# A change to a kernel

A Trainium2 kernel in Tile. Each change is traced through the code before it is run; then its result is given, and at the end why.

## The inputs

From the reference program:

~~~python
D_MODEL = 1024
BATCH = 1
SEQ = 512
DEPTH = 2
D_MIX = D_MODEL
CONV_DIM = D_MIX // 2
CONV_GROUPS = 8
CONV_WIDTH = 31
GLA_HEADS = 4
GLA_VAL_DIM = D_MIX // 2
GLA_HEAD_V = GLA_VAL_DIM // GLA_HEADS
GLA_KEY_DIM = GLA_VAL_DIM // 2
GLA_HEAD_K = GLA_KEY_DIM // GLA_HEADS
GATE_RANK = 16
GATE_TAU = 16.0
GLA_CHUNK = 64
IN_COLS = 2 * CONV_DIM + 2 * GLA_KEY_DIM + 2 * GLA_VAL_DIM + GATE_RANK
MEM_LEN = 256
X_HEADS = 4
X_HEAD_DIM = D_MODEL // X_HEADS
D_FF = int(math.ceil(8 * D_MODEL / 3 / 256) * 256)
DEEPNORM_ALPHA = (2 * DEPTH) ** 0.25
DEEPNORM_BETA = (8 * DEPTH) ** -0.25
LN_EPS = 1e-5
kernel_name = "hybrid_conv_gla_deepnorm_trunk"
_drawn_inputs = setup_inputs
def setup_inputs(seed: int = 0) -> dict:
    key = jax.random.key(seed)
    ks = jax.random.split(key, 24)
    nrm = lambda k, shape, scale: jax.random.normal(k, shape, jnp.float32) * scale
    gain = lambda k, shape: 1.0 + nrm(k, shape, 0.02)
    L = DEPTH
    return {
        "x": nrm(ks[0], (BATCH, SEQ, D_MODEL), 1.0),
        "mem": nrm(ks[1], (BATCH, MEM_LEN, D_MODEL), 1.0),
        "ln0_g": gain(ks[2], (D_MODEL,)),
        "ln0_b": nrm(ks[3], (D_MODEL,), 0.02),
        "w_in": nrm(ks[4], (L, D_MODEL, IN_COLS), D_MODEL ** -0.5),
        "w_a2": nrm(ks[5], (L, GATE_RANK, GLA_KEY_DIM), GATE_RANK ** -0.5),
        "b_a": nrm(ks[6], (L, GLA_KEY_DIM), 0.01),
        "conv_w": nrm(ks[7], (L, CONV_WIDTH, CONV_DIM), CONV_WIDTH ** -0.5),
        "conv_b": nrm(ks[8], (L, CONV_DIM), 0.02),
        "conv_ln_g": gain(ks[9], (L, CONV_DIM)),
        "conv_ln_b": nrm(ks[10], (L, CONV_DIM), 0.02),
        "gla_norm_g": gain(ks[11], (L, GLA_HEAD_V)),
        "w_mix_out": nrm(ks[12], (L, D_MIX, D_MODEL), DEEPNORM_BETA * D_MIX ** -0.5),
        "ln1_g": gain(ks[13], (L, D_MODEL)),
        "ln1_b": nrm(ks[14], (L, D_MODEL), 0.02),
        "w_xq": nrm(ks[15], (L, D_MODEL, D_MODEL), D_MODEL ** -0.5),
        "w_xkv": jnp.concatenate([
            nrm(ks[16], (L, D_MODEL, D_MODEL), D_MODEL ** -0.5),
            nrm(jax.random.fold_in(ks[16], 1), (L, D_MODEL, D_MODEL), DEEPNORM_BETA * D_MODEL ** -0.5)], axis=-1),
        "w_xo": nrm(ks[17], (L, D_MODEL, D_MODEL), DEEPNORM_BETA * D_MODEL ** -0.5),
        "ln2_g": gain(ks[18], (L, D_MODEL)),
        "ln2_b": nrm(ks[19], (L, D_MODEL), 0.02),
        "w_ffn_in": nrm(ks[20], (L, D_MODEL, 2 * D_FF), D_MODEL ** -0.5),
        "w_ffn_out": nrm(ks[21], (L, D_FF, D_MODEL), DEEPNORM_BETA * D_FF ** -0.5),
        "ln3_g": gain(ks[22], (L, D_MODEL)),
        "ln3_b": nrm(ks[23], (L, D_MODEL), 0.02),
    }
def setup_inputs(seed=0):
    import zlib
    import numpy as np
    out = dict(_drawn_inputs(seed))
    spreads = {}
    factors = {'b_a': 8.0, 'conv_b': 6.678, 'conv_ln_g': 24.45, 'conv_ln_b': 24.628, 'gla_norm_g': 21.96}
    for name, (base, spread) in spreads.items():
        noise = np.random.default_rng([zlib.crc32(name.encode()), seed]).standard_normal(out[name].shape)
        drawn = base * np.exp(spread * noise) if base else spread * noise
        out[name] = __import__('jax').numpy.asarray(drawn.astype(out[name].dtype))
    for name, factor in factors.items():
        out[name] = (out[name] * factor).astype(out[name].dtype)
    return out
~~~

## The kernel

This version passes the check below. Parts that the changes do not touch are left out, as marked.

~~~python
from contextlib import ExitStack, nullcontext
import numpy as np
import concourse.bacc as _bacc
import concourse.bass as bass
import concourse.tile as _tile
from concourse import mybir
from concourse._compat import with_exitstack
from concourse.bass_utils import run_bass_kernel_spmd
from concourse.masks import make_identity
F32 = mybir.dt.float32
F32R = mybir.dt.float32r
I32 = mybir.dt.int32
U8 = mybir.dt.uint8
AF = mybir.ActivationFunctionType
ALU = mybir.AluOpType
AX = mybir.AxisListType
P = 128
T = 512
D = 1024
L = 2
NT = T // P
NK = D // P
CD = 512
CW = 31
DFF = 2816
MEM = 256
CH = 64
RANK = 16
NCH = T // CH
XH = 4
ALPHA = (2 * L) ** 0.25
EPS = 1e-5
TAU = 16.0
QSCALE = 0.125
XSCALE = 1.0 / 16.0
RING = 4
NBLK = 15
RAW = 4
TMP = 4
EVB = 6
HP = 1500
NR = CW + 5
VS = (256.0 / 3.0) ** 2
BANKS = {"acc": 4, "tr": 2, "cv": 2}
@with_exitstack
def trunk(ctx: ExitStack, tc, a, out):
    nc = tc.nc
    PE, ACT, DVE, POOL = nc.tensor, nc.scalar, nc.vector, nc.gpsimd
    const = ctx.enter_context(tc.tile_pool(name="const", bufs=1))
    lay = ctx.enter_context(tc.tile_pool(name="lay", bufs=1))
    small = ctx.enter_context(tc.tile_pool(name="small", bufs=4))
    tmp = ctx.enter_context(tc.tile_pool(name="tmp", bufs=TMP))
    evp = ctx.enter_context(tc.tile_pool(name="evp", bufs=EVB))
    stage = ctx.enter_context(tc.tile_pool(name="stage", bufs=RAW))
    quad = ctx.enter_context(tc.tile_pool(name="quad", bufs=4))
    ring = ctx.enter_context(tc.tile_pool(name="ring", bufs=RING))
    blk = ctx.enter_context(tc.tile_pool(name="blk", bufs=NBLK))
    dram = ctx.enter_context(tc.tile_pool(name="dram", bufs=1, space=bass.MemoryType.DRAM))
    psum = ctx.enter_context(tc.tile_pool(name="psum", bufs=2, space=bass.MemoryType.PSUM))
    def f(ap):
        return ap.bitcast(F32)
    def bank(name, tag="acc"):
        return psum.tile([P, 512], F32, tag=tag, name=name, bufs=BANKS[tag])
    def block(shape, dt, name):
        return blk.tile(shape, dt, tag="b", name=name)
    def quarter(shape, name):
        return quad.tile(shape, F32, tag="s", name=name)
    ident = const.tile([P, P], F32, name="ident")
    make_identity(nc, ident)
    causal = const.tile([P, CH], U8, name="causal")
    causal_f = tmp.tile([P, T], F32, tag="t", name="causal_f")[:, :CH]
# ... lines 72 to 78 left out
    reset = const.tile([P, T], F32, name="reset")
    DVE.memset(reset, 1.0)
    DVE.memset(reset[:, 0::CH], 0.0)
    junk = const.tile([P, D], U8, name="junk")
    spin_ps = psum.tile([P, 512], F32, tag="cv", name="spin", bufs=BANKS["cv"])
    def spin(n):
        for _ in range(n):
            PE.matmul(spin_ps[:, :P], reset[:, :P], reset[:, :P], start=True, stop=True)
    spin(10)
    h = [const.tile([P, D], F32, name=f"h{i}") for i in range(NT)]
    def split(hi, lo, src, eng=DVE):
        ins = ACT.activation(hi, src, AF.Copy)
        eng.tensor_sub(lo, src, f(hi))
        return ins
    wlo = [[POOL, DVE], 0]
    def wlo_engines(*engs):
        wlo[0], wlo[1] = engs, 0
    def wlo_next():
        e = wlo[0][wlo[1] % len(wlo[0])]
        wlo[1] += 1
        return e
    def new_hT(name):
        return [[block([P, 4, T], F32R, f"hT{j}{i}_{name}") for i in range(2)] for j in range(2)]
    def mov_hT(hT):
        return lambda kt: (hT[0][kt // 4][:, kt % 4, :], hT[1][kt // 4][:, kt % 4, :])
    aside = []
    behind_act = []
    lo_end = [None]
    def behind(load):
        if aside:
            with tc.issue_after(load.ins):
                aside.pop(0)()
    def wchunk(src, nk, ncol, name, resident=False, fine=False, after=None):
        raw = stage.tile([P, 1024], F32, tag="raw", name=f"raw_{name}")
        rv = raw.rearrange("p (k c) -> p k c", k=nk)
        sv = src.rearrange("(k p) c -> p k c", p=P)
        if fine:
            for k in range(nk):
                nc.sync.dma_start(rv[:, k, :], sv[:, k, :])
        else:
            behind(nc.sync.dma_start(rv, sv))
        if resident:
            w = block([P, 2, 1024], F32R, f"w_{name}")
        else:
            w = ring.tile([P, 2, 1024], F32R, tag="w", name=f"w_{name}")
        eng, step = wlo_next(), 512 if fine else 1024
        for c0 in range(0, 1024, step):
            s = slice(c0, c0 + step)
            hold = behind_act.pop(0) if behind_act else None
            with tc.issue_after(hold.ins) if hold is not None else nullcontext():
                ACT.activation(w[:, 0, s], raw[:, s], AF.Copy)
            with tc.issue_after(after.ins) if after is not None else nullcontext():
                lo_end[0] = eng.tensor_sub(w[:, 1, s], raw[:, s], f(w[:, 0, s]))
        return (
            w[:, 0, :].rearrange("p (k c) -> p k c", k=nk),
            w[:, 1, :].rearrange("p (k c) -> p k c", k=nk),
        )
    def mm3(o, lh, ll, rh, rl, start, stop):
        PE.matmul(o, lh, rh, start=start, stop=False)
        PE.matmul(o, lh, rl, start=False, stop=False)
        return PE.matmul(o, ll, rh, start=False, stop=stop)
    def rstd_of(v, n, name):
        y = small.tile([P, n], F32, tag=f"ny{n}", name=f"y_{name}")
        t = small.tile([P, n], F32, tag=f"nt{n}", name=f"t_{name}")
        s = small.tile([P, n], F32, tag=f"ns{n}", name=f"s_{name}")
        DVE.tensor_scalar(y.bitcast(I32), v.bitcast(I32), -0.5, 1597463007.0 - 2.0 ** 31, ALU.mult, ALU.add)
        def vyy():
            if n > 1:
                DVE.tensor_mul(t, y, v)
                DVE.tensor_mul(t, t, y)
            else:
                DVE.tensor_scalar(t, y, v, y, ALU.mult, ALU.mult)
        def step(o, x, c, z):
            if n > 1:
                DVE.scalar_tensor_tensor(o, x, c, z, ALU.add, ALU.mult)
            else:
                DVE.tensor_scalar(o, x, c, z, ALU.add, ALU.mult)
        vyy()
        step(y, t, -3.0, y)
        vyy()
        step(s, t, -40.0 / 3.0, t)
        step(y, s, 80.0, y)
        return y
    def bcast_row(dst, src_row, n, q):
        q.dma_start(dst, src_row.unsqueeze(0).to_broadcast([P, n]))
    def load_gb(g, b, name, q=nc.sync):
        gb = block([P, 2, D], F32, f"gb_{name}")
        bcast_row(gb[:, 0, :], g, D, q)
        bcast_row(gb[:, 1, :], b, D, q)
        return gb
    def ln_stats(tt, name, n=2):
        return small.tile([P, n, 6], F32, tag=f"st{n}", name=f"st_{name}{tt}")
    def layer_norm(tt, sums, gb, name, hT=None, store=None):
        ht = h[tt]
        nm = small.tile([P, 1], F32, tag="nm", name=f"nm_{name}{tt}")
        v = small.tile([P, 1], F32, tag="v", name=f"v_{name}{tt}")
# ... lines 175 to 178 left out
        else:
            mv = small.tile([P, 2], F32, tag="mv", name=f"mv_{name}{tt}")
# ... lines 181 to 188 left out
        for i in range(2):
            for c0 in range(i * 512, (i + 1) * 512, 256 if tail else 512):
                s = slice(c0, c0 + (256 if tail else 512))
                DVE.scalar_tensor_tensor(ht[:, s], ht[:, s], y, gb[:, 1, s], ALU.mult, ALU.add)
                if store is not None:
                    (nc.scalar if c0 % 512 else nc.sync).dma_start(store[:, s], ht[:, s])
            if hT is None:
                continue
            pt = bank(f"lt_{name}{tt}_{i}", tag="tr")
# ... lines 198 to 203 left out
                continue
            ts_ = slice(tt * P, (tt + 1) * P)
            split(hT[0][i][:, :, ts_], hT[1][i][:, :, ts_], pv)
    def proj_feat(w, mov, specs, name, n=T, halves=False):
        work = []
        for si, (c0, ncol, evac) in enumerate(specs):
            kk = 1024 // ncol
            wcs = [wchunk(w[ci * kk * P:(ci + 1) * kk * P, c0:c0 + ncol], kk, ncol, f"{name}{si}{ci}")
                   for ci in range(NK // kk)]
            banks = [bank(f"pp_{name}{si}{m}") for m in range(ncol // P)]
            work.append((kk, wcs, banks, evac))
        parts = [(0, n // 2), (n // 2, n)] if halves else [(0, n)]
        for t0, t1 in parts:
            for kk, wcs, banks, evac in work:
                for ci, (wh, wl) in enumerate(wcs):
                    for m, bk in enumerate(banks):
                        ms = slice(m * P, (m + 1) * P)
                        for k in range(kk):
                            kt = ci * kk + k
                            mh, ml = mov(kt)
                            mm3(bk[:, t0:t1], wh[:, k, ms], wl[:, k, ms], mh[:, t0:t1],
                                ml[:, t0:t1], kt == 0, kt == NK - 1)
                if t1 == n:
                    with tc.high_priority(offset=HP):
                        for m, bk in enumerate(banks):
                            evac(m, bk[:, :n])
    def proj_tok(w, mov, c0, evac, name, groups=((0, 1), (2, 3)), after=None, pause=False):
        wcs = []
        def chunk(ci):
            wcs.append(wchunk(w[ci * 2 * P:(ci + 1) * 2 * P, c0:c0 + 512], 2, 512, f"{name}{ci}",
                              after=after if ci else None))
        for ci in range(3 if pause else 4):
            chunk(ci)
        for grp in groups:
            banks = {tt: bank(f"pt_{name}_{tt}") for tt in grp}
            for ci in range(4):
                if pause and ci == 3:
                    yield
                    chunk(3)
                    yield
                wh, wl = wcs[ci]
                for tt in grp:
                    tsl = slice(tt * P, (tt + 1) * P)
                    for k in range(2):
                        kt = ci * 2 + k
                        mh, ml = mov(kt)
                        mm3(banks[tt], mh[:, tsl], ml[:, tsl], wh[:, k, :], wl[:, k, :],
                            kt == 0, kt == NK - 1)
            with tc.high_priority(offset=HP):
                for tt in grp:
                    evac(tt, banks[tt])
            yield
    def run(gen):
        for _ in gen:
            pass
    def out_chunk(w, k, name, resident, after=None):
        return wchunk(w[k * P:(k + 1) * P, :], 1, D, f"{name}{k}", resident=resident, after=after)
    def out_proj(w, stat, name, scale, norm=None, fin=False, wcs=()):
        nk = len(stat)
        wcs = list(wcs)
        wcs += [out_chunk(w, k, name, k >= RING) for k in range(len(wcs), nk)]
        for tt in range(NT):
# ... lines 266 to 277 left out
            if norm is not None:
                st = ln_stats(tt, name, D // sw) if last else \
                    small.tile([P, 2], F32, tag="sums", name=f"sums_{name}{tt}")
# ... lines 281 to 288 left out
    def add_into(dst, src):
        POOL.dma_start(dst, src, accum_op=ALU.add, max_dma_last_dim=4096)
    class Quads:
        def __init__(self, name):
            self.name = name
            self.b = {(i, t): block([P, 2, 4, 256], F32R, f"B{i}{t}_{name}") for t in range(2) for i in range(2)}
            self.raw = {n: quarter([P, 4, 256], f"q{n}_{name}") for n in ("11", "21", "12")}
            self.d = {n: block([P, 2, 4, 256], F32R, f"{n}_{name}") for n in ("T3", "T1", "T2", "T4")}
            self.late = []
        def split_t(self, n, src, s, neg=False):
            hi, lo = self.d[n][:, 0, :, s], self.d[n][:, 1, :, s]
            if neg:
                ACT.activation(hi, src, AF.Copy, scale=-1.0)
                DVE.scalar_tensor_tensor(lo, src, -1.0, f(hi), ALU.mult, ALU.subtract)
            else:
                split(hi, lo, src)
# ... lines 305 to 318 left out
                def rest():
                    DVE.tensor_sub(r21, r11, r21)
                    self.split_t("T3", r12, s)
                    self.split_t("T2", r11, s, neg=True)
                    self.split_t("T4", r21, s)
                self.late.append(rest)
        def combine(self):
            for rest in self.late:
                rest()
            self.t = [self.d[n] for n in ("T3", "T1", "T2", "T4")]
    def load_quarter(w, kh, c0, name, raw=None):
        if raw is None:
            raw = stage.tile([P, 1024], F32, tag="raw", name=f"raw_{name}")
        nc.sync.dma_start(raw.rearrange("p (k c) -> p k c", k=4),
                          w[kh * 512:(kh + 1) * 512, c0:c0 + 256].rearrange("(k p) c -> p k c", p=P))
        return raw
    def split_quarter(raw, name):
        w = ring.tile([P, 2, 4, 256], F32R, tag="w", name=f"w_{name}")
        flat = w.rearrange("p j k c -> p j (k c)")
        split(flat[:, 0], flat[:, 1], raw)
        return w
    def swiglu_plain(w, q, j, dest, name):
# ... lines 341 to 352 left out
        with tc.high_priority(offset=HP):
            sg, uu = ([tmp.tile([P, T], F32, tag="t", name=f"{s}{j}{m}_{name}") for m in range(2)] for s in ("sg", "uu"))
# ... lines 355 to 360 left out
        def __init__(self, j0, nj, name):
            self.j0 = j0
            self.t = [[block([P, 4, T], F32R, f"p{j}{i}_{name}") for i in range(2)] for j in range(0, nj, 4)]
            self.stat = [(self.t[i // 4][0][:, i % 4, :], self.t[i // 4][1][:, i % 4, :]) for i in range(nj)]
        def second(self, j, sg, uu):
            pass
        def first(self, j, sg, uu):
            for m in range(2):
                split(*self.stat[j - self.j0 + m], sg[m])
    class PairQuads:
        PLACE = {"11": (0, 4, 6, 10), "21": (1, 5, 7, 11), "22": (2, 3, 8, 9)}
        SUMS = {"T1": 0, "T2": 1, "T4": 2, "T3": 3}
        def __init__(self, j0, name):
            self.j0 = j0
            self.t = [block([P, 2, 4, 256], F32R, f"pT{i}_{name}") for i in range(4)]
            self.b = [block([P, 2, 4, 256], F32R, f"pB{i}_{name}") for i in range(3)]
        def get(self, n, i):
            if n in self.SUMS:
                t, e = self.t[i], self.SUMS[n]
            else:
                e = self.PLACE[n][i]
                t, e = self.b[e // 4], e % 4
            return t[:, 0, e, :], t[:, 1, e, :]
        def second(self, j, sg, uu):
            i = (j - self.j0) // 2
            t3 = uu[1][:, 256:]
            DVE.tensor_sub(t3, sg[1][:, 256:], sg[0][:, 256:])
            split(*self.get("T3", i), t3)
            split(*self.get("22", i), sg[1][:, 256:])
        def first(self, j, sg, uu):
            i = (j - self.j0) // 2
            for m, n in enumerate(("11", "21")):
                split(*self.get(n, i), sg[m][:, :256])
            t1, t2, t4 = uu[0][:, :256], uu[0][:, 256:], uu[1][:, :256]
            DVE.tensor_sub(t1, sg[0][:, :256], sg[0][:, 256:])
            DVE.scalar_tensor_tensor(t2, t1, -1.0, sg[1][:, 256:], ALU.mult, ALU.subtract)
            DVE.scalar_tensor_tensor(t4, t2, -1.0, sg[1][:, :256], ALU.mult, ALU.subtract)
            split(self.t[i][:, 0, 0:2, :].rearrange("p e c -> p (e c)"),
                  self.t[i][:, 1, 0:2, :].rearrange("p e c -> p (e c)"), uu[0])
            split(*self.get("T4", i), t4)
    def quarter_of(w, c, k, u):
        v = w.rearrange("(q two p) c -> two p q c", two=2, p=P)
        return v[k][:, 2 * u:2 * u + 2, c * 512:(c + 1) * 512]
    def weight_sums(w, name):
        s = {n: [dram.tile([P, 2, 512], F32, tag=f"{n}{u}_{name}", name=f"{n}{u}_{name}") for u in range(2)]
             for n in ("S1", "S2", "S3", "S4")}
        def step(n, at, plus, u):
            nc.sync.dma_start(s[n][u], quarter_of(w, *at, u))
            add_into(s[n][u], s[plus][u] if plus in s else quarter_of(w, *plus, u))
        for n, at, plus in (("S3", (0, 0), (1, 0)), ("S2", (1, 1), "S3"), ("S1", (1, 0), (1, 1)), ("S4", (0, 1), "S2")):
            for u in range(2):
                aside.append(lambda n=n, at=at, plus=plus, u=u: step(n, at, plus, u))
        return s
    def out_proj_seven(w, sums, pq, name, scale):
        A = {"11": (0, 0), "12": (0, 1), "22": (1, 1)}
        def operand(n, u):
            raw = stage.tile([P, 1024], F32, tag="raw", name=f"raw_{n}{u}_{name}")
            src = sums[n][u] if n in sums else quarter_of(w, *A[n], u)
            nc.sync.dma_start(raw.rearrange("p (k c) -> p k c", k=2), src)
            wt = ring.tile([P, 2, 1024], F32R, tag="w", name=f"w_{n}{u}_{name}")
            split(wt[:, 0, :], wt[:, 1, :], raw)
            return wt
# ... lines 423 to 426 left out
        for n, b, g in plan:
            if g not in banks:
                banks[g] = [bank(f"fo{g}{i}_{name}", tag=tags[g]) for i in range(2)]
            ws[n] = [operand(n, u) for u in range(2)]
        def add(t, c, g, i):
            tt, cs = t * 2 + i, slice(c * 512, (c + 1) * 512)
            k = scale if (tt, c) not in seen else 1.0
            seen.add((tt, c))
            with tc.high_priority(offset=HP):
                DVE.scalar_tensor_tensor(h[tt][:, cs], h[tt][:, cs], k, banks[g][i], ALU.mult,
                                         ALU.subtract if c else ALU.add)
# ... lines 438 to 459 left out
    def swiglu_seven(w, q, j, dest, name):
# ... lines 461 to 479 left out
        def product(wq, b, banks, start, stop):
            for m in range(2):
                ms = slice(m * P, (m + 1) * P)
                for k in range(4):
                    wh, wl, bh, bl = wq[:, 0, k, ms], wq[:, 1, k, ms], b[:, 0, k, :], b[:, 1, k, :]
                    o = banks[m][:, :256]
                    PE.matmul(o, wh, bh, start=start and k == 0, stop=False, skip_group_check=True)
                    PE.matmul(o, wh, bl, start=False, stop=False, skip_group_check=True)
                    PE.matmul(o, wl, bh, start=False, stop=stop and k == 3, skip_group_check=True)
        def banks_of(s, tag):
            return [bank(n(f"{s}{m}"), tag=tag) for m in range(2)]
        def two(pool, cols, tag, s):
            return [pool.tile([P, cols], F32, tag=tag, name=n(f"{s}{m}")) for m in range(2)]
        def copies(s):
            x = two(evp, 256, "e", s)
            for m in range(2):
                ACT.activation(x[m], X[m][:, lo], AF.Copy)
            return x
        lo, hi = slice(0, 256), slice(256, 512)
        X = banks_of("fx", "acc")
        product(w1, q.b[0, 0], X, True, False)
        with tc.high_priority(offset=HP):
            x = copies("x")
        W = banks_of("fw", "cv")
        product(w7, t3, W, True, False)
        product(w6, t2, X, False, False)
        with tc.high_priority(offset=HP):
            u2 = copies("u2")
        Y = banks_of("fy", "tr")
        product(w2, q.b[1, 0], Y, True, True)
        with tc.high_priority(offset=HP):
# ... lines 511 to 515 left out
        with tc.high_priority(offset=HP):
# ... lines 517 to 522 left out
        with tc.high_priority(offset=HP):
# ... lines 524 to 530 left out
        with tc.high_priority(offset=HP):
# ... lines 532 to 537 left out
    mdram = [dram.tile([P, NK, MEM], F32, tag=f"mT{j}", name=f"mT{j}_dram") for j in range(2)]
    def mem_views(mT):
        return lambda kt: (mT[0][:, kt, :], mT[1][:, kt, :])
    def mem_again(l):
        mT = [block([P, NK, MEM], F32R, f"mT{j}_{l}") for j in range(2)]
        for j in range(2):
            POOL.dma_start(mT[j], mdram[j])
        return mem_views(mT)
    def mem_T(name):
        mT = [block([P, NK, MEM], F32R, f"mT{j}_{name}") for j in range(2)]
        mraws = block([P, 2, D], F32, f"mem_{name}")
        def load(mt, i):
            cs = slice(i * 512, i * 512 + 512)
            nc.sync.dma_start(mraws[:, mt, cs], a["mem"][0, mt * P:(mt + 1) * P, cs])
        def turn(mt, i):
            pt = bank(f"mt{mt}{i}_{name}", tag="tr")
            for k in range(4):
                last = PE.transpose(pt[:, k * P:(k + 1) * P], mraws[:, mt, (i * 4 + k) * P:(i * 4 + k + 1) * P], ident)
            ks, ms_ = slice(i * 4, i * 4 + 4), slice(mt * P, (mt + 1) * P)
            return last, split(mT[0][:, ks, ms_], mT[1][:, ks, ms_], pt.rearrange("p (k t) -> p k t", k=4))
        return mT, load, turn
    def new_K(l):
        return [block([P, NK, MEM], F32R, f"KT{j}_{l}") for j in range(2)]
    def mem_K(l, mT, KT, pr):
        proj_feat(a["w_xkv"][l], mT,
                  [(pr * 256, 256, lambda m, ps: split(KT[0][:, pr * 2 + m, :], KT[1][:, pr * 2 + m, :], ps))],
                  f"xk{pr}_{l}", n=MEM)
    def new_V(l):
        return [block([P, 2, D], F32R, f"V{j}_{l}") for j in range(2)]
    def mem_V(l, mT, V, c, **kw):
        cs = slice(c * 512, (c + 1) * 512)
        return proj_tok(a["w_xkv"][l], mT, D + c * 512,
                     lambda mt, ps: split(V[0][:, mt, cs], V[1][:, mt, cs], ps), f"xv{c}_{l}", groups=((0, 1),), **kw)
    def load_x(*tts):
        for tt in tts:
            nc.sync.dma_start(h[tt], a["x"][0, tt * P:(tt + 1) * P, :])
    mT_tiles, mem_load, mem_turn = mem_T("0")
    mT = mem_views(mT_tiles)
    lnrow = tmp.tile([P, T], F32, tag="t", name="lnrow")[:2 * NK, :P]
    V = new_V(0)
    wlo_engines(DVE)
    def first_V():
        w = a["w_xkv"][0]
        banks = [bank(f"pt_xv_first_{mt}") for mt in range(2)]
        wcs = []
        def chunk(ci, hold):
            fine = ci < 2
            behind_act.extend([hold] * (2 if fine else 1))
            wcs.append(wchunk(w[ci * 2 * P:(ci + 1) * 2 * P, D:D + 512], 2, 512, f"xv_first{ci}", fine=fine))
        def work(ci, mt):
            for k in range(2):
                kt = ci * 2 + k
                mh, ml = mT(kt)
                s = slice(mt * P, (mt + 1) * P)
                end = mm3(banks[mt], mh[:, s], ml[:, s], wcs[ci][0][:, k, :], wcs[ci][1][:, k, :], kt == 0, kt == NK - 1)
            return end
        def turn_after(end, *quarter):
            with tc.issue_after(end.ins):
                return mem_turn(*quarter)[1]
        mem_load(0, 0)
        turned, copied = mem_turn(0, 0)
        with tc.issue_after(turned.ins):
            spin(5)
        chunk(0, copied)
        mem_load(1, 0)
        copied = turn_after(work(0, 0), 1, 0)
        chunk(1, copied)
        mem_load(0, 1)
        copied = turn_after(work(1, 0), 0, 1)
        chunk(2, copied)
        mem_load(1, 1)
        copied = turn_after(work(0, 1), 1, 1)
        chunk(3, copied)
        for ci, mt in ((1, 1), (2, 0), (2, 1), (3, 0), (3, 1)):
            end = work(ci, mt)
        def evict():
            for mt in range(2):
                split(V[0][:, mt, :512], V[1][:, mt, :512], banks[mt])
        return end, lo_end[0], evict
    V0_end, lo0_end, V0_evict = first_V()
    load_x(0, 1, 2, 3)
    nc.sync.dma_start(lnrow[0:NK, :], a["ln0_g"].rearrange("(k p) -> k p", p=P))
    nc.sync.dma_start(lnrow[NK:2 * NK, :], a["ln0_b"].rearrange("(k p) -> k p", p=P))
    KT = new_K(0)
    hT = new_hT("ln0")
    with tc.high_priority(offset=HP):
        mv0 = const.tile([P, NT, 2], F32, name="mv0")
        v0 = const.tile([P, NT], F32, name="v0")
        b0 = const.tile([P, NT], F32, name="b0")
        for tt in range(NT):
            st = ln_stats(tt, "ln0")
            with tc.issue_after(lo0_end.ins):
                for i in range(2):
                    DVE.bn_stats(st[:, i, :], h[tt][:, i * 512:(i + 1) * 512])
            DVE.bn_aggr(mv0[:, tt, :], st)
        DVE.tensor_scalar(v0, mv0[:, :, 1], EPS, VS, ALU.add, ALU.mult)
        y0 = rstd_of(v0, NT, "ln0")
        chain_end = DVE.scalar_tensor_tensor(b0, mv0[:, :, 0], -1.0, y0, ALU.mult, ALU.mult)
    with tc.issue_after(chain_end.ins):
        V0_evict()
    V1 = mem_V(0, mT, V, 1, after=chain_end, pause=True)
    with tc.issue_after(V0_end.ins):
        next(V1)
    pl = bank("lncol_ps", tag="tr")
    with tc.issue_after(V0_end.ins):
        PE.transpose(pl[:, :2 * NK], lnrow, ident[:2 * NK, :2 * NK])
    lncol = const.tile([P, 2 * NK], F32, name="lncol")
    with tc.issue_after(chain_end.ins):
        DVE.tensor_copy(lncol, pl[:, :2 * NK])
    with tc.high_priority(offset=HP):
        for tt in range(NT):
            normed = ACT.activation(h[tt], h[tt], AF.Identity, scale=y0[:, tt:tt + 1], bias=b0[:, tt:tt + 1])
        with tc.issue_after(normed.ins):
            next(V1)
        for k in range(NK):
            pt = bank(f"lt_ln0_{k}", tag=("tr", "cv")[k % 2])
            for tt in range(NT):
                turned = PE.transpose(pt[:, tt * P:(tt + 1) * P], h[tt][:, k * P:(k + 1) * P], ident)
            xf = tmp.tile([P, T], F32, tag="t", name=f"xf{k}")
# ... lines 657 to 664 left out
    def residual0(*tts):
        if not gb0:
            gb0.append(load_gb(a["ln0_g"], a["ln0_b"], "ln0"))
        gb, = gb0
        for tt in tts:
            POOL.tensor_mul(h[tt], h[tt], gb[:, 0, :])
            POOL.tensor_add(h[tt], h[tt], gb[:, 1, :])
    w2 = lay.tile([6 * RANK, 256], F32R, name="w2")
    chan = lay.tile([P, 4, NR], F32, name="chan")
    for l in range(L):
        n_ = lambda s: f"{s}_{l}"
        w_in = a["w_in"][l]
        rows = stage.tile([NR, CD], F32, tag="raw", name=n_("rows"))
# ... lines 678 to 687 left out
        nba = lay.tile([P, 2], F32, name=n_("nba"), tag="nba")
        DVE.tensor_scalar(nba, chan[:, 0:2, CW + 3], -1.0, None, ALU.mult)
        gnorm = chan[:, 0, CW + 4:CW + 5]
        mov = mov_hT(hT)
        wlo_engines(DVE)
        u = block([P, 4, T], F32, n_("u"))
        accs = [quarter([P, 2, T], n_(f"acc{i}")) for i in range(2)]
# ... lines 695 to 700 left out
        dec = small.tile([P, 2, NCH], F32, tag="dec", name=n_("dec"), bufs=1)
        def conv_in(half):
            def ev_g(m, ps):
                ACT.activation(u[:, half * 2 + m, :], ps, AF.Sigmoid)
            def ev_a(m, ps):
                DVE.tensor_mul(u[:, half * 2 + m, :], u[:, half * 2 + m, :], ps)
            proj_feat(w_in, mov, [(CD + half * 256, 256, ev_g), (half * 256, 256, ev_a)], n_(f"c{half}"),
                      halves=half == 0 and l > 0)
# ... lines 709 to 721 left out
        def gates():
            R2 = 2 * RANK
            wraw = stage.tile([P, 256 + NK * RANK], F32, tag="raw", name=n_("wa_raw"))
# ... lines 725 to 728 left out
            wa = tmp.tile([P, NK, 2, RANK], F32R, tag="t", name=n_("wa"))
# ... lines 730 to 737 left out
            a_sb = tmp.tile([3 * R2, T], F32R, tag="t", name=n_("a_sb"))
# ... lines 739 to 767 left out
        if l > 0:
            mT = mem_again(l)
            KT = new_K(l)
# ... lines 771 to 773 left out
        conv_taps(1)
        def ev_q(m, ps):
            DVE.scalar_tensor_tensor(qe[:, m, :], ps, QSCALE, qe[:, m, :], ALU.mult, ALU.mult)
        def ev_k(m, ps):
            DVE.tensor_mul(ke[:, m, :], ps, ke[:, m, :])
            DVE.tensor_mul(kd[:, m, :], ps, kd[:, m, :])
# ... lines 780 to 789 left out
        S = block([P, NCH, 2, P], F32, n_("S"))
# ... lines 791 to 815 left out
        def conv_norm():
            for g in range(2):
                mv2 = small.tile([P, 2, 2], F32, tag="mv2", name=n_(f"mv2{g}"), bufs=2)
                v2 = small.tile([P, 2], F32, tag="v2", name=n_(f"v2{g}"), bufs=2)
                b2 = small.tile([P, 2], F32, tag="b2", name=n_(f"b2{g}"), bufs=2)
                pts = []
                for i in range(2):
                    tt = g * 2 + i
                    pt = bank(n_(f"cvt{tt}"), tag="cv")
                    pts.append(pt)
                    for ct in range(4):
                        PE.transpose(pt[:, ct * P:(ct + 1) * P], accs[ct // 2][:, ct % 2, tt * P:(tt + 1) * P], ident)
                    st = small.tile([P, 6], F32, tag="st1", name=n_(f"cst{tt}"))
                    DVE.bn_stats(st, pt)
                    DVE.bn_aggr(mv2[:, i, :], st)
                DVE.tensor_scalar(v2, mv2[:, :, 1], EPS, VS, ALU.add, ALU.mult)
                y2 = rstd_of(v2, 2, n_(f"cln{g}"))
                end = DVE.scalar_tensor_tensor(b2, mv2[:, :, 0], -1.0, y2, ALU.mult, ALU.mult)
                for i in range(2):
                    tt = g * 2 + i
                    for j in range(2):
                        ACT.activation(accs[j][:, :, tt * P:(tt + 1) * P],
                                       pts[i][:, j * 2 * P:(j + 1) * 2 * P].rearrange("p (c f) -> p c f", c=2),
                                       AF.Identity, scale=y2[:, i:i + 1], bias=b2[:, i:i + 1])
                yield end
            for ct in range(4):
                pt = bank(n_(f"cvb{ct}"), tag="cv")
                for tt in range(NT):
                    PE.transpose(pt[:, tt * P:(tt + 1) * P], accs[ct // 2][:, ct % 2, tt * P:(tt + 1) * P], ident)
                sl_ = tmp.tile([P, T], F32, tag="t", name=n_(f"csl{ct}"))
                ACT.activation(sl_, pt, AF.Silu, scale=chan[:, ct, 32:33], bias=chan[:, ct, 33:34])
                split(cUh[:, ct, :], cUl[:, ct, :], sl_)
        cOh = block([P, 4, T], F32R, n_("cOh"))
        cOl = block([P, 4, T], F32R, n_("cOl"))
        def ev_r(tt, ps):
            ACT.activation(gr[:, tt, :], ps, AF.Silu)
        gr = block([P, NT, 512], F32, n_("gr"))
        proj_r = proj_tok(w_in, mov, 2048, ev_r, n_("r"))
        def gla_pair(g, after=None):
            pa = [bank(n_(f"pa{g}{i}"), tag="tr") for i in range(2)]
            for ti in range(2):
                for hd in range(4):
                    hp, i = hd // 2, hd % 2
                    hb, c0 = i * CH, (ti * 2 + hp) * CH
                    for ci in range(2):
                        c = (g * 2 + ti) * 2 + ci
                        cs = slice(c * CH, (c + 1) * CH)
                        PE.matmul(pa[i][ci * CH:(ci + 1) * CH, c0:c0 + CH], ke[hb:hb + CH, hp, cs],
                                  qe[hb:hb + CH, hp, cs], start=True, stop=True)
            for i in range(2):
                for ci in range(2):
                    cs = slice(ci * CH, (ci + 1) * CH)
                    DVE.copy_predicated(attT[cs, :, i::2, cs],
                                        causal[cs].unsqueeze(1).unsqueeze(1).to_broadcast([CH, 2, 2, CH]),
                                        pa[i][cs, :4 * CH].rearrange("p (t h c) -> p t h c", t=2, h=2))
            next(proj_r, None)
            po = [bank(n_(f"po{g}{i}"), tag="tr") for i in range(2)]
            for ti in range(2):
                tt = g * 2 + ti
                for hd in range(4):
                    hp, i = hd // 2, hd % 2
                    c0 = (ti * 2 + hp) * P
                    PE.matmul(po[i][:, c0:c0 + P], attT[:, ti, hd, :], v[:, tt, hd * P:(hd + 1) * P],
                              start=(ti == 0 and hp == 0), stop=False, skip_group_check=True)
            for ti in range(2):
                for hd in range(4):
                    hp, i = hd // 2, hd % 2
                    hb, c0 = i * CH, (ti * 2 + hp) * P
                    for ci in range(2):
                        c = (g * 2 + ti) * 2 + ci
                        if c == 0:
                            continue
                        PE.matmul(po[i][ci * CH:(ci + 1) * CH, c0:c0 + P],
                                  qe[hb:hb + CH, hp, c * CH:(c + 1) * CH], S[hb:hb + CH, c, hp, :],
                                  start=False, stop=(ti == 1 and ci == 1 and hp == 1), skip_group_check=True)
            ms = small.tile([P, 8], F32, tag="ms", name=n_(f"ms{g}"), bufs=2)
            pos = [po[hd % 2][:, (ti * 2 + hd // 2) * P:(ti * 2 + hd // 2 + 1) * P] for ti in range(2) for hd in range(4)]
            for x in range(8):
                ACT.activation(junk[:, :P], pos[x], AF.Square, accum_out=ms[:, x:x + 1])
            with tc.issue_after(after.ins) if after is not None else nullcontext():
                DVE.tensor_scalar(ms, ms, VS / P, VS * EPS, ALU.mult, ALU.add)
            rs = rstd_of(ms, 8, n_(f"rms{g}"))
            for ti in range(2):
                tt = g * 2 + ti
                tsl = slice(tt * P, (tt + 1) * P)
                og = tmp.tile([P, T], F32, tag="t", name=n_(f"og{tt}"))
                for hd in range(4):
                    hs = slice(hd * P, (hd + 1) * P)
                    x = ti * 4 + hd
                    DVE.scalar_tensor_tensor(og[:, hs], pos[x], rs[:, x:x + 1], gr[:, tt, hs], ALU.mult, ALU.mult)
                pt = bank(n_(f"ogt{tt}"), tag="tr")
                for hd in range(4):
                    hs = slice(hd * P, (hd + 1) * P)
                    PE.transpose(pt[:, hs], og[:, hs], ident)
                ptv = pt.rearrange("p (h t) -> p h t", h=4)
                ACT.activation(cOh[:, :, tsl], ptv, AF.Copy, scale=gnorm)
                DVE.scalar_tensor_tensor(cOl[:, :, tsl], ptv, gnorm, f(cOh[:, :, tsl]), ALU.mult, ALU.subtract)
        if l > 0:
            V = new_V(l)
            wlo_engines(DVE)
        if l == 0:
            for j in range(2):
                aside.append(lambda j=j: nc.sync.dma_start(mdram[j], f(mT_tiles[j])))
        mem_K(l, mT, KT, 0)
        cn, end0 = conv_norm(), None
        if l == 0:
            with tc.high_priority(offset=HP):
                end0 = next(cn)
        gla_pair(0, end0)
        run(proj_r)
        wlo_engines(DVE)
        for pr in range(1, 4):
            mem_K(l, mT, KT, pr)
        for c in range(2) if l > 0 else ():
            run(mem_V(l, mT, V, c))
        wlo_engines(DVE)
        mo = [out_chunk(a["w_mix_out"][l], k, n_("mo"), True, end0) for k in range(4)] if l == 0 else []
        with tc.high_priority(offset=HP):
            end1 = next(cn)
            run(cn)
            gla_pair(1)
        mo += [out_chunk(a["w_mix_out"][l], k, n_("mo"), False, end1) for k in range(4, 8)] if l == 0 else []
        wlo_engines(DVE)
        gb = load_gb(a["ln1_g"][l], a["ln1_b"][l], n_("ln1"))
        stat = [(cUh[:, i, :], cUl[:, i, :]) for i in range(4)] + [(cOh[:, i, :], cOl[:, i, :]) for i in range(4)]
        hT = new_hT(n_("ln1"))
        out_proj(a["w_mix_out"][l], stat, n_("mo"), ALPHA, wcs=mo,
                 norm=lambda tt, st: layer_norm(tt, st, gb, n_("ln1"), hT))
        mov = mov_hT(hT)
        wlo_engines(DVE)
        w_q = a["w_xq"][l]
        oT = [(block([P, 4, T], F32R, n_(f"oTh{i}")), block([P, 4, T], F32R, n_(f"oTl{i}"))) for i in range(2)]
        def xq(hds, halves=False):
            qs = [block([P, 2, 2, T], F32R, n_(f"xq{hd}")) for hd in hds]
            proj_feat(w_q, mov, [(hd * 256, 256, lambda m, ps, q=q: split(q[:, 0, m, :], q[:, 1, m, :], ps))
                                 for hd, q in zip(hds, qs)], n_(f"xq{hds[0]}"), halves=halves)
            return qs
        def scores(hd, qh):
            pt_ = [bank(n_(f"pT{hd}_{m}"), tag="tr") for m in range(2)]
            for t2 in range(2):
# ... lines 956 to 963 left out
                mx = small.tile([P, 2], F32, tag="mx", name=n_(f"mx{hd}{t2}"))
                DVE.reduce_max(mx, s3, axis=AX.X)
                DVE.tensor_scalar(mx, mx, -XSCALE, None, ALU.mult)
                ssum = small.tile([P, 2], F32, tag="ss", name=n_(f"ss{hd}{t2}"))
                p_ = tmp.tile([P, 2, MEM], F32, tag="t", name=n_(f"p{hd}{t2}"))
# ... lines 969 to 977 left out
            PT = block([P, 2, 2, T], F32R, n_(f"PT{hd}"))
# ... lines 979 to 981 left out
        def attn_out(hd, PT):
            oh, ol = oT[hd // 2]
            for e in range(2):
                po = bank(n_(f"o{hd}{e}"), tag="cv" if hd == XH - 1 else "acc")
                es = slice(hd * 256 + e * P, hd * 256 + (e + 1) * P)
                for m in range(2):
                    mm3(po, V[0][:, m, es], V[1][:, m, es], PT[:, 0, m, :], PT[:, 1, m, :], m == 0, m == 1)
                i = (hd % 2) * 2 + e
                split(oh[:, i, :], ol[:, i, :], po)
# ... lines 991 to 1021 left out
            def norm(tt, st):
                layer_norm(tt, st, gb3, n_("ln3"), hT,
                           store=out[0, tt * P:(tt + 1) * P, :] if l == L - 1 else None)
            out_proj(w_part, p.stat, n_(f"fo{part}"), scale, norm=norm, fin=l == L - 1)
_NAMES = [
# ... lines 1027 to 1030 left out
def kernel(**inputs):
    arrays = {n: np.ascontiguousarray(np.asarray(inputs[n])) for n in _NAMES}
    nc = _bacc.Bacc("TRN2", target_bir_lowering=False, num_devices=1, dynamic_dma_scratch_size=1024)
    aps = {
        n: nc.dram_tensor(n, list(v.shape), mybir.dt.from_np(v.dtype), kind="ExternalInput").ap()
        for n, v in arrays.items()
    }
    o = nc.dram_tensor("out_0_dram", [1, T, D], F32, kind="ExternalOutput")
    with _tile.TileContext(nc, schedule_with_timeline_sim=True) as tc:
        trunk(tc, aps, o.ap())
    r = run_bass_kernel_spmd(nc, [arrays], core_ids=[0])
    return r.results[0]["out_0_dram"]
~~~

## The check

Each version is built for the chip and then run in the instruction-level simulator with its race detector on. The run must end, and the outputs must be finite and agree with the reference within bounds. A version can fail by a data race, a semaphore race, a deadlock, NaN or inf, wrong values, a read of memory that it has not written, or a refusal by the build. The simulator fills memory that was never written with NaN and refuses most reads of bytes that still belong to an earlier tile. Tile gives a tile its slot at its first write; tiles of one tag take their slots in the order in which the code first writes them, while other ready work may be reordered; a deadlock over slots is found when the kernel is built. The race detector takes semaphore waits and drains, with what follows from them, as order. Queue order serves between TensorE's matmuls and transposes, except in the row-tile case below; on another engine it does not order a compute instruction's write after an earlier compute instruction's read, whatever the distance. It also counts as data races, when nothing orders them, two engines on one PSUM bank and 32-partition quadrant, reads included; two matmuls from different row tiles of one tiling mode into one bank and quadrant; and two Pool instructions in which different Q7 cores both read or both write the same 16 partitions, the cores being counted from each operand's start partition. A wait on an engine's compute instruction covers its earlier compute instructions. Most reads of SBUF or PSUM bytes last written under another tensor's name are refused, padding included.

## Change 1, to the kernel above

~~~diff
--- before.py
+++ after.py
@@ -84,7 +84,7 @@
     def spin(n):
         for _ in range(n):
             PE.matmul(spin_ps[:, :P], reset[:, :P], reset[:, :P], start=True, stop=True)
-    spin(10)
+    spin(5)
     h = [const.tile([P, D], F32, name=f"h{i}") for i in range(NT)]
     def split(hi, lo, src, eng=DVE):
         ins = ACT.activation(hi, src, AF.Copy)
@@ -204,11 +204,11 @@
                 continue
             ts_ = slice(tt * P, (tt + 1) * P)
             split(hT[0][i][:, :, ts_], hT[1][i][:, :, ts_], pv)
-    def proj_feat(w, mov, specs, name, n=T, halves=False):
+    def proj_feat(w, mov, specs, name, n=T, halves=False, after=None):
         work = []
         for si, (c0, ncol, evac) in enumerate(specs):
             kk = 1024 // ncol
-            wcs = [wchunk(w[ci * kk * P:(ci + 1) * kk * P, c0:c0 + ncol], kk, ncol, f"{name}{si}{ci}")
+            wcs = [wchunk(w[ci * kk * P:(ci + 1) * kk * P, c0:c0 + ncol], kk, ncol, f"{name}{si}{ci}", after=after)
                    for ci in range(NK // kk)]
             banks = [bank(f"pp_{name}{si}{m}") for m in range(ncol // P)]
             work.append((kk, wcs, banks, evac))
@@ -232,8 +232,12 @@
         def chunk(ci):
             wcs.append(wchunk(w[ci * 2 * P:(ci + 1) * 2 * P, c0:c0 + 512], 2, 512, f"{name}{ci}",
                               after=after if ci else None))
-        for ci in range(3 if pause else 4):
+        for ci in range(1 if pause else 4):
             chunk(ci)
+        if pause:
+            yield
+            for ci in (1, 2):
+                chunk(ci)
         for grp in groups:
             banks = {tt: bank(f"pt_{name}_{tt}") for tt in grp}
             for ci in range(4):
@@ -558,10 +562,13 @@
         return mT, load, turn
     def new_K(l):
         return [block([P, NK, MEM], F32R, f"KT{j}_{l}") for j in range(2)]
-    def mem_K(l, mT, KT, pr):
-        proj_feat(a["w_xkv"][l], mT,
-                  [(pr * 256, 256, lambda m, ps: split(KT[0][:, pr * 2 + m, :], KT[1][:, pr * 2 + m, :], ps))],
-                  f"xk{pr}_{l}", n=MEM)
+    def later(ins):
+        return tc.issue_after(ins.ins) if ins is not None else nullcontext()
+    def mem_K(l, mT, KT, pr, after=None, evict_after=None):
+        def evac(m, ps):
+            with later(evict_after):
+                split(KT[0][:, pr * 2 + m, :], KT[1][:, pr * 2 + m, :], ps)
+        proj_feat(a["w_xkv"][l], mT, [(pr * 256, 256, evac)], f"xk{pr}_{l}", n=MEM, after=after)
     def new_V(l):
         return [block([P, 2, D], F32R, f"V{j}_{l}") for j in range(2)]
     def mem_V(l, mT, V, c, **kw):
@@ -584,8 +591,8 @@
             fine = ci < 2
             behind_act.extend([hold] * (2 if fine else 1))
             wcs.append(wchunk(w[ci * 2 * P:(ci + 1) * 2 * P, D:D + 512], 2, 512, f"xv_first{ci}", fine=fine))
-        def work(ci, mt):
-            for k in range(2):
+        def work(ci, mt, ks=(0, 1)):
+            for k in ks:
                 kt = ci * 2 + k
                 mh, ml = mT(kt)
                 s = slice(mt * P, (mt + 1) * P)
@@ -593,23 +600,27 @@
             return end
         def turn_after(end, *quarter):
             with tc.issue_after(end.ins):
-                return mem_turn(*quarter)[1]
+                return mem_turn(*quarter)
         mem_load(0, 0)
         turned, copied = mem_turn(0, 0)
         with tc.issue_after(turned.ins):
-            spin(5)
+            spin(3)
         chunk(0, copied)
         mem_load(1, 0)
-        copied = turn_after(work(0, 0), 1, 0)
+        turned, copied = turn_after(work(0, 0, (0,)), 1, 0)
         chunk(1, copied)
         mem_load(0, 1)
-        copied = turn_after(work(1, 0), 0, 1)
+        with tc.issue_after(turned.ins):
+            work(0, 0, (1,))
+            turned, copied = turn_after(work(0, 1), 0, 1)
         chunk(2, copied)
         mem_load(1, 1)
-        copied = turn_after(work(0, 1), 1, 1)
+        with tc.issue_after(turned.ins):
+            turned, copied = turn_after(work(1, 0), 1, 1)
         chunk(3, copied)
-        for ci, mt in ((1, 1), (2, 0), (2, 1), (3, 0), (3, 1)):
-            end = work(ci, mt)
+        with tc.issue_after(turned.ins):
+            for ci, mt in ((1, 1), (2, 0), (2, 1), (3, 0), (3, 1)):
+                end = work(ci, mt)
         def evict():
             for mt in range(2):
                 split(V[0][:, mt, :512], V[1][:, mt, :512], banks[mt])
@@ -620,13 +631,16 @@
     nc.sync.dma_start(lnrow[NK:2 * NK, :], a["ln0_b"].rearrange("(k p) -> k p", p=P))
     KT = new_K(0)
     hT = new_hT("ln0")
+    V1 = mem_V(0, mT, V, 1, pause=True)
+    next(V1)
+    V1_lo = lo_end[0]
     with tc.high_priority(offset=HP):
         mv0 = const.tile([P, NT, 2], F32, name="mv0")
         v0 = const.tile([P, NT], F32, name="v0")
         b0 = const.tile([P, NT], F32, name="b0")
         for tt in range(NT):
             st = ln_stats(tt, "ln0")
-            with tc.issue_after(lo0_end.ins):
+            with tc.issue_after((V1_lo if tt == NT - 1 else lo0_end).ins):
                 for i in range(2):
                     DVE.bn_stats(st[:, i, :], h[tt][:, i * 512:(i + 1) * 512])
             DVE.bn_aggr(mv0[:, tt, :], st)
@@ -635,8 +649,7 @@
         chain_end = DVE.scalar_tensor_tensor(b0, mv0[:, :, 0], -1.0, y0, ALU.mult, ALU.mult)
     with tc.issue_after(chain_end.ins):
         V0_evict()
-    V1 = mem_V(0, mT, V, 1, after=chain_end, pause=True)
-    with tc.issue_after(V0_end.ins):
+    with tc.issue_after(chain_end.ins), tc.issue_after(V0_end.ins):
         next(V1)
     pl = bank("lncol_ps", tag="tr")
     with tc.issue_after(V0_end.ins):
@@ -834,10 +847,10 @@
                 for i in range(2):
                     tt = g * 2 + i
                     for j in range(2):
-                        ACT.activation(accs[j][:, :, tt * P:(tt + 1) * P],
+                        took = ACT.activation(accs[j][:, :, tt * P:(tt + 1) * P],
                                        pts[i][:, j * 2 * P:(j + 1) * 2 * P].rearrange("p (c f) -> p c f", c=2),
                                        AF.Identity, scale=y2[:, i:i + 1], bias=b2[:, i:i + 1])
-                yield end
+                yield end, took
             for ct in range(4):
                 pt = bank(n_(f"cvb{ct}"), tag="cv")
                 for tt in range(NT):
@@ -851,7 +864,7 @@
             ACT.activation(gr[:, tt, :], ps, AF.Silu)
         gr = block([P, NT, 512], F32, n_("gr"))
         proj_r = proj_tok(w_in, mov, 2048, ev_r, n_("r"))
-        def gla_pair(g, after=None):
+        def gla_pair(g):
             pa = [bank(n_(f"pa{g}{i}"), tag="tr") for i in range(2)]
             for ti in range(2):
                 for hd in range(4):
@@ -892,8 +905,8 @@
             pos = [po[hd % 2][:, (ti * 2 + hd // 2) * P:(ti * 2 + hd // 2 + 1) * P] for ti in range(2) for hd in range(4)]
             for x in range(8):
                 ACT.activation(junk[:, :P], pos[x], AF.Square, accum_out=ms[:, x:x + 1])
-            with tc.issue_after(after.ins) if after is not None else nullcontext():
-                DVE.tensor_scalar(ms, ms, VS / P, VS * EPS, ALU.mult, ALU.add)
+            yield
+            DVE.tensor_scalar(ms, ms, VS / P, VS * EPS, ALU.mult, ALU.add)
             rs = rstd_of(ms, 8, n_(f"rms{g}"))
             for ti in range(2):
                 tt = g * 2 + ti
@@ -916,26 +929,43 @@
         if l == 0:
             for j in range(2):
                 aside.append(lambda j=j: nc.sync.dma_start(mdram[j], f(mT_tiles[j])))
-        mem_K(l, mT, KT, 0)
-        cn, end0 = conv_norm(), None
-        if l == 0:
+        cn = conv_norm()
+        if l > 0:
+            mem_K(l, mT, KT, 0)
+            run(gla_pair(0))
+            run(proj_r)
+            wlo_engines(DVE)
+            for pr in range(1, 4):
+                mem_K(l, mT, KT, pr)
+            for c in range(2):
+                run(mem_V(l, mT, V, c))
+            mo = []
             with tc.high_priority(offset=HP):
-                end0 = next(cn)
-        gla_pair(0, end0)
-        run(proj_r)
-        wlo_engines(DVE)
-        for pr in range(1, 4):
-            mem_K(l, mT, KT, pr)
-        for c in range(2) if l > 0 else ():
-            run(mem_V(l, mT, V, c))
-        wlo_engines(DVE)
-        mo = [out_chunk(a["w_mix_out"][l], k, n_("mo"), True, end0) for k in range(4)] if l == 0 else []
-        with tc.high_priority(offset=HP):
-            end1 = next(cn)
-            run(cn)
-            gla_pair(1)
-        mo += [out_chunk(a["w_mix_out"][l], k, n_("mo"), False, end1) for k in range(4, 8)] if l == 0 else []
-        wlo_engines(DVE)
+                run(cn)
+                run(gla_pair(1))
+        else:
+            gla = gla_pair(0)
+            next(gla)
+            with tc.high_priority(offset=HP):
+                end0, took0 = next(cn)
+            mem_K(l, mT, KT, 0, evict_after=end0)
+            with later(end0):
+                run(gla)
+            run(proj_r)
+            wlo_engines(DVE)
+            with tc.high_priority(offset=HP):
+                end1, took1 = next(cn)
+            for pr in range(1, 4):
+                mem_K(l, mT, KT, pr, after=end0 if pr > 1 else None, evict_after=end1 if pr > 1 else end0)
+            mo = []
+            for k in range(8):
+                behind_act.append(took1 if k > 1 else None)
+                mo.append(out_chunk(a["w_mix_out"][l], k, n_("mo"), k < 4, end1))
+                if k == 3:
+                    with tc.high_priority(offset=HP):
+                        run(cn)
+                        with later(end1):
+                            run(gla_pair(1))
         gb = load_gb(a["ln1_g"][l], a["ln1_b"][l], n_("ln1"))
         stat = [(cUh[:, i, :], cUl[:, i, :]) for i in range(4)] + [(cOh[:, i, :], cOl[:, i, :]) for i in range(4)]
         hT = new_hT(n_("ln1"))
~~~

### Trace

1. Hunks, in order.
 - `spin(10)` becomes `spin(5)`: one PSUM bank, tag `cv`.
 - `proj_feat` gains `after`, passed to `wchunk`.
 - `proj_tok` with `pause` yields after chunk 0, then makes chunks 1 and 2: tags `raw` and `w`.
 - `later` is new. `mem_K` gains `after` and `evict_after`.
 - `first_V`: `work` takes `ks`, `turn_after` returns a pair, and work is chained after `turned`: tags `tr` and `acc`, tile `mT`.
 - V1 starts before the ln0 statistics, and the tt = 3 `bn_stats` follow `V1_lo`.
 - `conv_norm` yields `(end, took)`.
 - `gla_pair` becomes a generator that yields after the squares.
 - The mixing part of the layer is split into `l > 0` and `l == 0` orders: tags `w`, `raw`, `acc`, `tr`, `cv`, `t` and `b`, and small tiles.

2. Spins. `spin_ps[:, :P]` is written by matmuls of `reset`, which is set by two memsets just above. Nothing reads the result, so a lower count changes only timing, such as how long the `cv` bank is busy. Closed.

3. `first_V`: does each `work` read an `mT` part already turned?
 - `work(0, 0, (0,))` reads kt 0 of mt 0, from turn (0,0), with `start` true at kt 0.
 - Turn (1,0) follows. Then `work(0, 0, (1,))` takes kt 1 of mt 0, and `work(0, 1)` takes kt 0 and 1 of mt 1, which turn (1,0) gave.
 - `work(1, 0)` takes kt 2 and 3 of mt 0.
 - After turn (1,1), the list (1,1), (2,0), (2,1), (3,0), (3,1) ends at kt 7, where `stop` is true.
 
 Each mt gets kt 0..7 once, in its own `acc` bank. The holds in `behind_act` are 2+2+1+1, popped by 2+2+1+1 slices. All edges point to instructions traced earlier. Closed by `kt == 0, kt == NK - 1`.

4. V1 count of `next`. The new first `next(V1)` makes chunk 0. The second makes chunks 1 and 2, runs ci 0..2 and yields at `pause and ci == 3`. The third makes chunk 3. What consumes the rest is left out, but the generator is at the same point as before when that code is reached.
 
 Can the chain wait on itself? The tt = 3 `bn_stats` follow `V1_lo`. That subtraction needs the fifth ring slot, i.e. the release of `xv_first0`, whose last readers are `work(0, 0, (1,))` and `work(0, 1)`. Neither needs `chain_end`. The DVE subtractions of chunks 1 and 2 follow `chain_end`, and the chunks need `xv_first1` and `xv_first2` released, which `V0_end` covers. No cycle.

5. `conv_norm` and the `l > 0` branch. `run(cn)` discards the tuples. `run(gla_pair(0))` and `run(gla_pair(1))` exhaust the generators. `mem_K(l, mT, KT, 0)` stands before `gla_pair(0)`, so between the first `next(proj_r, None)` and `run(proj_r)` only `gla_pair` code runs, on tags `tr`, `t` and small tiles. Closed for layer 1.

6. `l == 0`: the first statements are `gla = gla_pair(0)` and `next(gla)`. The body runs up to its `yield`, passing `next(proj_r, None)`. That call starts `proj_tok(w_in, mov, 2048, ev_r, ...)`, with default groups `((0, 1), (2, 3))` and `pause=False`.
 - `for ci in range(1 if pause else 4): chunk(ci)` makes four `ring` tiles, tag `w`. `RING = 4`, so when all four are written the ring is full.
 - Group (0, 1) takes two `acc` banks, multiplies all four chunks, evicts through `ev_r`, then `yield`.
 - Group (2, 3) has not been traced. It reads the same `wcs[0..3]`, so no ring slot is released until its matmuls run. They are traced at `run(proj_r)`.

7. What is traced between that `yield` and `run(proj_r)`?
 - The `po` matmuls and squares: `tr`.
 - `end0, took0 = next(cn)`: `cv` and small tiles.
 - `mem_K(l, mT, KT, 0, evict_after=end0)`: this is `proj_feat` with ncol 256, kk 4, hence two `wchunk` calls that are not resident, so two `w` tiles of the ring, and two `acc` banks `pp_xk0_00` and `pp_xk0_01`.
 - `run(gla)`: `tr` and `t`.
 
 So `mem_K` asks for ring tiles five and six while the four `r` tiles still have readers to come.

8. Can the scheduler run group (2, 3) first and free the ring? Its first matmul writes `pt_r_2`, tag `acc`. Tiles of one tag are first written in code order, and in the code `pp_xk0_00` and `pp_xk0_01` are first written before `pt_r_2` and `pt_r_3`. So:
 - the first write of `pp_xk0_00` is a matmul that reads the xk0 chunk-0 weights;
 - those weights need a `w` slot, i.e. the release of the first `r` tile;
 - that release needs the group (2, 3) matmuls on chunk 0;
 - those matmuls need `pt_r_2` written, which must come after `pp_xk0_00`.
 
 This is a closed cycle. A free `acc` bank does not break it: group (0, 1) uses two of four, and the order within the tag holds, not the count. Staging does not help either: the `raw` tiles of `r` are released after their splits, so the xk0 loads can land, but the ring write stays blocked.

9. Did the earlier order contain this? There, `mem_K(l, mT, KT, 0)` came before `gla_pair(0, end0)`, and `gla_pair(0)` to `run(proj_r)` requested no `w` and no `acc` tile besides those of `proj_r`. The two xk0 chunks were thus free before the four `r` chunks filled the ring. The new order removes that separation in layer 0 only.

10. Could left-out code have advanced `proj_r` earlier? It is created right before `def gla_pair`, and every line from there to `run(proj_r)` is printed. The only `next` on it is in `gla_pair`. Could the ring be larger? `ring = ... bufs=RING` with `RING = 4`; `wchunk` makes every non-resident tile with `tag="w"`. The finding stands.

11. Remaining places.
 - The `evict_after` edges: `end1` needs `cvt2` and `cvt3`, whose `cv` slots need the ACT reads of `cvt0` and `cvt1`. Those depend on no `acc` or `w` tile, so mem_K 1..3 would not cycle on them. mem_K 3's banks need mem_K 1's eviction, which follows only `end0`.
 - `mo`: one `behind_act.append` precedes each `out_chunk`, and each pops one entry; `None` gives `nullcontext()`.
 - Values: `gr` for tt 0, 1 comes from group (0, 1) before `run(gla)`, and for tt 2, 3 from `run(proj_r)` before `gla_pair(1)`. No data fault shows.
 - Blocks: `gr` is now first written before `KT`, but both precede `cOh` and `cOl` in either order, with `hT` alive.

12. Weighing. The only fault found is the slot cycle between tags `w` and `acc` in layer 0. It does not depend on timing and is met while the schedule is built, before any simulation. The forecast is a deadlock over slots: xk0's weights wait for ring slots held by `proj_r`, whose second group waits behind xk0's banks.

Verdict before the run: it deadlocks (chance of passing: 6 in 100).

### Result

The version deadlocked.

~~~text
DeadlockException: Deadlock detected!
Tile w_xk0_000_1388 (needed by I-1389, InstActivation from kernel.py::129) is waiting for a slot of tag 'w' of pool 'ring' (bufs=4); all of that tag's slots are held by w_r_00_1248, w_r_01_1254, w_r_02_1259, w_r_03_1264.
Tile raw_xk2_000_1638 (needed by I-1639, InstDMACopy from kernel.py::119) is waiting for a slot of tag 'raw' of pool 'stage' (bufs=4); all of that tag's slots are held by raw_xk0_000_1386, raw_xk0_001_1391, raw_xk1_000_1574, raw_xk1_001_1579.
Tile pa10_0_1822 (needed by I-1824, InstMatmult from kernel.py::876) is waiting for a slot of tag 'tr' of pool 'psum' (bufs=2); all of that tag's slots are held by ogt0_0_1467, ogt1_0_1479.
If the tiles on a line above must be live at the same time, raise bufs= for their tag or give some of them another tag.
  line 1069, in kernel: with _tile.TileContext(nc, schedule_with_timeline_sim=True) as tc:
~~~

## Trying a fix

Step 8 found this cycle: `w_xk0_000_1388` waits for `ring` slots held by `w_r_00_1248` to `w_r_03_1264`. Group (2, 3), which would release them, stands behind xk0's `acc` banks. Layer 0 must finish `proj_r` before `mem_K` starts; moving `run(proj_r)` suffices.

~~~diff
--- before.py
+++ after.py
@@ -949,8 +949,8 @@
             with tc.high_priority(offset=HP):
                 end0, took0 = next(cn)
+            run(proj_r)
             mem_K(l, mT, KT, 0, evict_after=end0)
             with later(end0):
                 run(gla)
-            run(proj_r)
             wlo_engines(DVE)
             with tc.high_priority(offset=HP):
~~~

Group (2, 3) now writes `pt_r_2` and `pt_r_3` before xk0's banks, so its matmuls release the four ring tiles without needing `mem_K`. xk0 then takes banks freed by `ev_r`. The `raw` and `tr` waits should clear as followers. The remaining risk is a hidden fault over `b` slots, where `gr` now precedes `KT` and left-out lines hide some lifetimes; the printed edges all point backward. Chance of passing: 83 in 100.

The patched version passed the check.

The run bears out that the cycle is gone and that the `raw` and `tr` waits clear with it; the patched version was not run on a chip. The patch cures the fault. The try's "must" is too strict: the kernel before the change traces `mem_K(l, mT, KT, 0)` ahead of `gla_pair(0, end0)`, which starts `proj_r`, and it passes the check. It gives up tracing `mem_K` between the two groups of `proj_r`. Running `proj_r` to its end at `next(proj_r, None)` is another place, untested. The forecast's "`pt_r_2` and `pt_r_3`" are `pt_r_0_2` and `pt_r_0_3`.

## Why change 1 failed

The rule that decides the case is the check's own: tiles of one tag are first written in the code's order, so a later tile cannot take a free bank ahead of an earlier one. A paused generator therefore must not hold slots that the code traced before its resumption still needs where the tiles that it has yet to write, to make its remaining reads, stand in some tag behind tiles of that code whose first writes wait for those slots. Before the change, `mem_K(l, mT, KT, 0)` stood ahead of `gla_pair(0, end0)`, which protected these lines.

On a chip. The build stops while the instructions are being ordered, so no program exists and nothing reaches a chip.

The trace in hindsight. The trace's forecast was right, and step 8 decided it. The message confirms the `w` half; the `acc` half rests on the stated order rule, as no line names `acc`.

Steps 7 and 8 misname banks. "`pp_xk0_00` and `pp_xk0_01`" are `pp_xk0_000` and `pp_xk0_001`, since the name passed is `xk0_0` and `si` and `m` are appended. Step 8's "`pt_r_2`" and "`pt_r_3`" are `pt_r_0_2` and `pt_r_0_3`. The argument is unaffected. Steps 5 and 7 also list the tags of the `gla_pair` code without `b`, though that code first writes `cOh` and `cOl`, and step 7's entries for the squares, which first write `ms`, and for `run(gla)` leave out the small tiles; neither list omits a `w` or `acc` tile.

Step 11 named no second fault. Its edges and `mo` order stand unchanged in the patched version, which passed.

To carry over. When a change moves a call that takes tiles between two resumptions of a generator, list per tag the tiles the paused generator still has to read and those it has yet to write first. If the moved call needs a slot that the tiles still to be read hold, and, in the tag of a tile that the generator must write to make those reads, the call's own first write waits for that slot and precedes the generator's, the code-order rule closes a cycle.
